# A change to a kernel

A Trainium2 kernel in raw Bass. Each change is traced through the code before it is run; then its result is given, and at the end why.

## The inputs

From the reference program:

~~~python
D_MODEL = 2048
BATCH = 1
SEQ = 256
DEPTH = 1
GLA_HEADS = 4
GLA_DK = 128
GLA_DV = 256
GLA_RANK = 16
GLA_GATE_TEMP = 16.0
GLA_CHUNK = 64
GLA_K = GLA_HEADS * GLA_DK
GLA_V = GLA_HEADS * GLA_DV
MOBA_HEADS = 8
MOBA_HD = 128
MOBA_W = MOBA_HEADS * MOBA_HD
MOBA_BLOCK = 256
MOBA_TOPK = 3
MOBA_QCHUNK = 32
IN_SIZES = (GLA_K, GLA_K, GLA_V, GLA_V, GLA_RANK, MOBA_W, MOBA_W, MOBA_W, D_MODEL, D_MODEL)
IN_WIDTH = sum(IN_SIZES)
FFN_DIM = 5632
CONV_WIDTH = 3
N_MOD = 6
EPS = 1e-6
kernel_name = "hybrid_gla_moba_convffn_block"
_drawn_inputs = setup_inputs
def setup_inputs(seed: int = 0) -> dict:
    key = jax.random.key(seed)
    ks = jax.random.split(key, 20)
    D, L = D_MODEL, DEPTH
    def w(k, shape, fan_in, s=1.0):
        return jax.random.normal(k, shape, jnp.float32) * (s * fan_in ** -0.5)
    def gain(k, shape):
        return 1.0 + 0.05 * jax.random.normal(k, shape, jnp.float32)
    return {
        "x": jax.random.normal(ks[0], (BATCH, SEQ, D), jnp.float32),
        "c": jax.random.normal(ks[1], (BATCH, D), jnp.float32),
        "w_ada": w(ks[2], (L, D, N_MOD * D), D, 0.5),
        "b_ada": 0.02 * jax.random.normal(ks[3], (L, N_MOD * D), jnp.float32),
        "g_pre_mix": gain(ks[4], (L, D)),
        "w_in": w(ks[5], (L, D, IN_WIDTH), D),
        "w_alpha_up": w(ks[6], (L, GLA_RANK, GLA_K), GLA_RANK),
        "b_alpha": 0.1 * jax.random.normal(ks[7], (L, GLA_K), jnp.float32),
        "g_gla_head": gain(ks[8], (L, GLA_DV)),
        "w_gla_out": w(ks[9], (L, GLA_V, D), GLA_V),
        "w_moba_out": w(ks[10], (L, MOBA_W, D), MOBA_W),
        "w_o": w(ks[11], (L, D, D), D),
        "g_post_mix": gain(ks[12], (L, D)),
        "g_pre_ffn": gain(ks[13], (L, D)),
        "w_up": w(ks[14], (L, D, 2 * FFN_DIM), D),
        "w_conv": w(ks[15], (L, CONV_WIDTH, 2 * FFN_DIM), CONV_WIDTH),
        "b_conv": 0.02 * jax.random.normal(ks[16], (L, 2 * FFN_DIM), jnp.float32),
        "w_down": w(ks[17], (L, FFN_DIM, D), FFN_DIM),
        "g_post_ffn": gain(ks[18], (L, D)),
    }
def setup_inputs(seed=0):
    import zlib
    import numpy as np
    out = dict(_drawn_inputs(seed))
    spreads = {}
    factors = {'b_alpha': 4.361,
     'g_gla_head': 4.412,
     'g_post_mix': 3.842,
     'g_pre_ffn': 2.85,
     'b_conv': 7.648,
     'g_post_ffn': 4.078}
    for name, (base, spread) in spreads.items():
        noise = np.random.default_rng([zlib.crc32(name.encode()), seed]).standard_normal(out[name].shape)
        drawn = base * np.exp(spread * noise) if base else spread * noise
        out[name] = __import__('jax').numpy.asarray(drawn.astype(out[name].dtype))
    for name, factor in factors.items():
        out[name] = (out[name] * factor).astype(out[name].dtype)
    return out
~~~

## The kernel

This version passes the check below. Parts that the changes do not touch are left out, as marked.

~~~python
import concourse.bass as bass
from concourse import mybir
from contextlib import ExitStack
F32 = mybir.dt.float32
F32R = mybir.dt.float32r
U8 = mybir.dt.uint8
ALU = mybir.AluOpType
ACT = mybir.ActivationFunctionType
AX = mybir.AxisListType
ds = bass.ds
P = 128
KB = 1024
def layer_kernel(nc, x, c, w_ada, b_ada, g_pre_mix, w_in, w_alpha_up, b_alpha, g_gla_head, w_gla_out,
                 w_moba_out, w_o, g_post_mix, g_pre_ffn, w_up, w_conv, b_conv, w_down, g_post_ffn, out):
    TOK, D = x.shape[1], x.shape[2]
    TT = TOK // P
    KT = D // P
    FFN = w_down.shape[1]
    FT = FFN // P
# ... lines 20 to 27 left out
    CW = 2048
# ... lines 29 to 35 left out
    HEAD_N, MERGE_N = 12, 16
    UP_ITERS = FFN // 256
    W_LOW = 24
    W_HEAD = 33
    W_MERGE = W_HEAD + HEADS * HEAD_N
    W_WO = W_MERGE + MERGE_N
    W_UP = W_WO + KT
    W_DOWN = W_UP + 4 * UP_ITERS
# ... lines 44 to 61 left out
    M_SH1, M_SC1, M_GT1, M_SH2, M_SC2, M_GT2 = range(6)
# ... lines 63 to 76 left out
    with ctx:
# ... lines 78 to 83 left out
        lo = at("lo", 0, [4, CW], F32R)
        hi = at("hi", 32, [4, CW], F32R)
        hT = at("hT", 64, [KT, 2 * TOK], F32R)
# ... lines 87 to 94 left out
        mods = at("mods", 99.25, [6, KT])
        ccol = at("ccol", 99.625, [KT])
        scol = at("scol", 99.6875, [KT])
        stat = at("stat", 99.75, [48])
# ... lines 99 to 102 left out
        yt = at("yt", 100, [TT, D])
        junk2 = at("junk2", 116, [D])
        h32b = at("h32b", 124, [2, 4, P])
# ... lines 106 to 109 left out
        asp = at("asp", 116, [4, 2 * TOK], F32R)
# ... lines 111 to 117 left out
        x2 = at("x2", 132, [TT, D])
# ... lines 119 to 146 left out
        mT = at("mT", 160, [KT, 2 * TOK], F32R)
        G1 = at("G1", 192, [D])
        aT = at("aT", 160, [FT, TOK])
        ps = ctx.enter_context(nc.psum_tensor("ps", [P, 8, 512], F32))
        COL_PRE1, COL_PRE2, COL_GH, COL_CONV = 96, 128, 160, 162
        COL_CB = COL_CONV + 3 * 2 * FT
        def sems(names):
            return [sem(n) for n in names.split()]
        c_in, x_in, rows_in, gate_in, xr_in, bias_in, g1_in, g2_in = sems("c_in x_in rows_in gate_in xr_in bias_in g1_in g2_in")
        arr = sems("arr0 arr1 arr2 arr3")
        unit_in = sems("unit_in0 unit_in1 unit_in2 unit_in3 unit_in4 unit_in5 unit_in6 unit_in7")
        ada_in = sems("ada_in0 ada_in1")
        hi_done, lo_done, used = sems("hi_done lo_done used")
        pool_step, dve_step, act_step, conv_step = sems("pool_step dve_step act_step conv_step")
        unit_done, ada_used, acc_zero, mod_done, mods_ready, part_read = sems(
            "unit_done ada_used acc_zero mod_done mods_ready part_read")
# ... lines 163 to 169 stand in the diff
        cross, evac, vm_evac = sems("cross evac vm_evac")
        e_ready, exp_done, level_ready, gram_done, select_done, a01_done = sems(
            "e_ready exp_done level_ready gram_done select_done a01_done")
        av_done, ot_done, sq_done, ss_done, rs_done, tanh_done, og_f = sems(
            "av_done ot_done sq_done ss_done rs_done tanh_done og_f")
        qk_done, nb_ready, p_ready, pn_ready, pt_done, ptc_done, pv_done, om_f = sems(
            "qk_done nb_ready p_ready pn_ready pt_done ptc_done pv_done om_f")
        oo_hi, oo_ready, sig_done, gated_y, m_done, mt_done, mt_hi, mt_ready = sems(
            "oo_hi oo_ready sig_done gated_y m_done mt_done mt_hi mt_ready")
        g_done, g_ready = sems("g_done g_ready")
        y_done, ysq, ysum, ysqrt, y_read, x2_ready, x2n_ready = sems("y_done ysq ysum ysqrt y_read x2_ready x2n_ready")
        cross5, up_ready, cb_done, conv_g, gelu_done, conv_done = sems("cross5 up_ready cb_done conv_g gelu_done conv_done")
        a_hi, a_ready, out_ready, out_done = sems("a_hi a_ready out_ready out_done")
# ... lines 183 to 186 left out
            return (5 * I + g + 1) % 2
        def og_tile(t):
            return t if t < 4 else t + 4
        def om_tile(t):
            return t + 4 if t < 4 else t + 8
        def merge_bank(c, branch):
            return (2, 0)[branch] if c % 2 == 0 else (4, 6)[branch]
        def mt_bank(c):
            return 0 if c % 2 == 0 else 6
# ... lines 196 to 201 stand in the diff
                sp.dma_start(dst, src).then_inc(arr[w % 4], 16)
            def grid(w, n):
                return raw[:, w % 4, :].rearrange("p (k n) -> p k n", n=n)
            def load_grid(w, src, k0, kn, col, n):
                for j in range(2):
                    a, b = kn * j // 2, kn * (j + 1) // 2
                    fill(w, grid(w, n)[:, a:b, :], src[:, k0 + a:k0 + b, col:col + n])
            def load_head(I, n):
                w = W_HEAD + HEAD_N * I + n
# ... lines 211 to 219 left out
            def load_row(w, src, kt):
                for j in range(2):
                    fill(w, raw[:, w % 4, 1024 * j:1024 * (j + 1)], src[:, kt, 1024 * j:1024 * (j + 1)])
# ... lines 223 to 231 left out
            for w in range(W_HEAD):
                if w >= 4:
                    sp.wait_ge(used, w - 3)
# ... lines 235 to 244 left out
            for I in range(HEADS):
                for n in range(HEAD_N):
                    sp.wait_ge(used, W_HEAD + HEAD_N * I + n - 3)
                    load_head(I, n)
            for m, (cb, branch, half) in enumerate(MERGE):
                sp.wait_ge(used, W_MERGE + m - 3)
                load_grid(W_MERGE + m, wmo if branch else wgo, 4 * half, 4, 512 * cb, 512)
            for kt in range(KT):
                sp.wait_ge(used, W_WO + kt - 3)
                load_row(W_WO + kt, wo, kt)
                if kt == 4:
                    sp.wait_ge(oo_ready, 4)
                    sp.dma_start(x2[:, :, :], x_v).then_inc(xr_in, 16)
            with sp.Fori(0, UP_ITERS) as i:
                for n in range(4):
                    w = W_UP + n
                    sp.wait_ge(used, 4 * i + w - 3)
# ... lines 262 to 264 left out
            with sp.Fori(0, FT // 4) as i:
                for n in range(4):
                    w = W_DOWN + n
                    sp.wait_ge(used, 4 * i + w - 3)
                    for j in range(2):
                        fill(w, raw[:, w % 4, 1024 * j:1024 * (j + 1)], wdn[:, ds(4 * i + n, 1), 1024 * j:1024 * (j + 1)])
            for tt in range(TT):
                for half in range(2):
                    cs = slice(1024 * half, 1024 * (half + 1))
                    sp.wait_ge(out_ready, 2 * tt + half + 1)
                    sp.dma_start(out_v[:, tt, cs], yo[:, tt, cs]).then_inc(out_done, 16)
            sp.wait_ge(out_done, 32 * TT)
        @block.gpsimd
        def _(pool):
# ... lines 279 to 312 left out
            for u in range(8 * KT):
# ... lines 314 to 322 left out
                if u == 6 * KT + 2:
                    bias_row(6, acc_a)
                    pool.wait_ge(h2_ready, 8)
# ... lines 326 to 332 left out
        def _(act):
            steps = [0]
            def link(ins):
                steps[0] += 1
                ins.then_inc(act_step, 1)
                act.wait_ge(act_step, steps[0])
# ... lines 339 to 356 left out
            for tt in range(TT):
                act.activation(junk[:, :], xn[:, tt, :], ACT.Square, accum_out=stat[:, tt:tt + 1]).then_inc(xsq, 1)
                act.wait_ge(xsq, tt + 1)
            act.activation(stat[:, 2:4], stat[:, 0:2], ACT.Sqrt, scale=1.0 / D, bias=eps[:, :]).then_inc(xsqrt, 1)
            for b in range(8):
                act.wait_ge(xt_done, b + 1)
                act.activation(xT[:, 2 * b:2 * b + 2, TOK:], ps[:, (b + 2) % 8, :].rearrange("p (k t) -> p k t", k=2), ACT.Copy).then_inc(xt_read, 1)
            def h_part(q):
                act.wait_ge(mods_ready, q + 1)
# ... lines 366 to 369 left out
                for j in range(2):
                    k = 4 * q + j
                    ins = act.activation(h32[:, j, :], xT[:, k, TOK:], ACT.Identity,
                                         bias=mods[:, M_SH1, k:k + 1], scale=mods[:, M_SC1, k:k + 1])
                ins.then_inc(h_act, 1)
                act.wait_ge(h_act, q + 1)
                act.activation(hT[:, 4 * q:4 * q + 2, 0:TOK], h32[:, 0:2, :], ACT.Copy).then_inc(h_hi, 1)
                act.wait_ge(h_dve, q + 1)
                act.activation(hT[:, 4 * q + 2:4 * q + 4, 0:TOK], h32[:, 2:4, :], ACT.Copy).then_inc(h_hi, 1)
# ... lines 379 to 382 left out
            def gate_out(w):
                q, s = gate_at(w)
                if w != W_LOW and gate_copied(q, s):
                    cb, pair = GATE_CB[q][s], GATE_PAIR[q][s]
                    act.wait_ge(used, w + 1)
                    act.activation(GA[:, cb // 4, :, 512 * (cb % 4):512 * (cb % 4 + 1)], ps[:, 2 * pair:2 * pair + 2, :],
                                   ACT.Copy).then_inc(gate_copy, 1)
            for w in range(W_HEAD):
# ... lines 391 to 393 left out
                if w == W_LOW:
                    act.wait_ge(used, w + 1)
                    act.activation(galow_x[0:RANK, :], ps[0:RANK, 7, TOK:], ACT.Copy).then_inc(low_x, 1)
                if w < W_LOW and w % 8 == 6 and w // 8 < 3:
                    h_part(w // 8 + 1)
                if w == W_LOW + 2:
# ... lines 400 to 403 left out
                    act.activation(zabs[:, :, :], zabs[:, :, :], ACT.Ln, bias=1.0).then_inc(z_ln, 1)
            def tail(prev, n):
                if n == 0:
                    for hd in range(2):
                        act.wait_ge(pt_done, 2 * prev + hd + 1)
                        act.activation(pT[:, hd, :], ps[:, 6 + hd, 0:3 * P], ACT.Copy).then_inc(ptc_done, 1)
                    act.wait_ge(ss_done, prev + 1)
                    act.activation(rs[:, :], ps[:, 5, 0:TOK], ACT.Sqrt, scale=1.0 / DV, bias=eps[:, :]).then_inc(rs_done, 1)
                    act.wait_ge(evac, 5 * prev + 5)
                    act.activation(tg[:, :, :], grt[:, :, :], ACT.Tanh, scale=0.5).then_inc(tanh_done, 1)
                if n == 2:
                    t = om_tile(2 * prev)
                    act.wait_ge(pv_done, prev + 1)
                    act.activation(oo[:, t:t + 2, :], ps[:, 6:8, 0:TOK], ACT.Copy).then_inc(om_f, 1)
            def branch_hi(chunk):
                cs = slice(4 * chunk, 4 * chunk + 4)
                act.activation(og_om[:, cs, 0:TOK], oo[:, cs, :], ACT.Copy).then_inc(oo_hi, 1)
            for I in range(HEADS):
                for n in range(HEAD_N):
                    w = W_HEAD + HEAD_N * I + n
                    if I == HEADS - 1 and n == HEAD_N - 1:
                        act.wait_ge(used, w)
# ... lines 426 to 429 left out
                    if n in (1, 3, 5, 9, 11):
                        g = n // 2 if n < 6 else (n - 3) // 2
                        b = 2 * group_pair(I, g)
                        act.wait_ge(used, w + 1)
                        if g == 0:
                            if I:
                                act.wait_ge(evac, 5 * I - 1)
                            act.activation(tmp[:, 0, 0, :], ps[:, b, TOK:], ACT.Copy, scale=SCALE).then_inc(cross, 1)
                            act.activation(tmp[:, 0, 1, :], ps[:, b + 1, TOK:], ACT.Copy).then_inc(cross, 1)
                        elif g == 3:
                            act.activation(vmv[:, :, :], ps[:, b:b + 2, :], ACT.Copy).then_inc(vm_evac, 1)
                        else:
# ... lines 442 to 444 left out
                            act.activation(tmp[:, slot, :, :], ps[:, b:b + 2, TOK:], ACT.Copy).then_inc(cross, 1)
# ... lines 446 to 448 left out
                    if n == 3:
                        act.wait_ge(gram_done, 9 * I + 2)
                        act.activation(A[:, 1, :], ps[:, 5, 0:P], ACT.Copy).then_inc(a01_done, 1)
# ... lines 452 to 454 left out
                    if n == 9:
                        act.wait_ge(nb_ready, I + 1)
                        for hd in range(2):
                            for qt in range(TT):
                                v = ssb[:, hd, TOK * qt:TOK * (qt + 1)]
                                j = 2 * hd + qt
                                act.activation(v, v, ACT.Exp, scale=SCALE, bias=stat[:, 20 + j:21 + j],
                                               accum_out=stat[:, 24 + j:25 + j]).then_inc(p_ready, 1)
                    if n == 11:
                        act.wait_ge(av_done, I + 1)
                        act.activation(ot[:, :, :], ps[:, 4, :].rearrange("p (e t) -> p e t", e=2), ACT.Copy).then_inc(ot_done, 1)
# ... lines 466 to 471 left out
            def merged_hi(cb):
                act.wait_ge(mt_done, cb + 1)
                b = mt_bank(cb)
                act.activation(mT[:, 4 * cb:4 * cb + 4, 0:TOK], ps[:, b:b + 2, :].rearrange("p b (k t) -> p (b k) t", k=2),
                               ACT.Copy).then_inc(mt_hi, 1)
# ... lines 477 to 483 left out
                    branch_hi(2)
                if m == 2:
                    act.wait_ge(om_f, HEADS)
                    branch_hi(3)
                if m in (3, 4, 6, 8):
                    gate_sigmoid({3: 0, 4: 1, 6: 2, 8: 3}[m])
            for kt in range(KT - 3):
                split_hi(W_WO + kt + 3)
# ... lines 492 to 502 stand in the diff
                act.activation(stat[:, 4 + tt:5 + tt], stat[:, 4 + tt:5 + tt], ACT.Sqrt, scale=1.0 / D, bias=eps[:, :]).then_inc(ysqrt, 1)
            def x2_factor(tt):
                act.wait_ge(x2_ready, tt + 1)
# ... lines 506 to 531 stand in the diff
                act.wait_ge(used, 4 * i + W_UP + n + 1)
                act.wait_ge(conv_done, q + 2)
                act.activation(cv[:, :, :], ps[:, 2 * g:2 * g + 2, TOK:], ACT.Copy).then_inc(cross5, 1)
                act.wait_ge(up_ready, q + 1)
                for ct in range(2):
                    f = 2 * i + FT * g + ct
                    act.activation(cv[:, ct, :], up[:, ct, 2:], ACT.Identity, scale=cols[:, ds(f + COL_CONV + 4 * FT, 1)],
                                   bias=cols[:, ds(f + COL_CB, 1)]).then_inc(cb_done, 1)
                if g == 1:
                    act.wait_ge(conv_g, i + 1)
                    act.activation(cv[:, :, :], cv[:, :, :], ACT.Gelu_apprx_tanh).then_inc(gelu_done, 1)
            def act_hi(kt, k):
                act.activation(asp[:, k, 0:TOK], aT[:, ds(kt, 1), :], ACT.Copy).then_inc(a_hi, 1)
            def up_pass(i, last):
                for n in range(4):
# ... lines 547 to 553 left out
                    act.activation(hi[:, w % 4, :], raw[:, w % 4, :], ACT.Copy).then_inc(hi_done, 1)
# ... lines 555 to 557 left out
            def down_step(i, n, split):
                w = W_DOWN + n
                act.wait_ge(used, 4 * i + w + 1)
                act_hi(4 * i + n + 4, n)
                if split:
                    act.wait_ge(arr[(w + 3) % 4], 32 * i + fills(w + 3))
                    act.activation(hi[:, (w + 3) % 4, :], raw[:, (w + 3) % 4, :], ACT.Copy).then_inc(hi_done, 1)
            with act.Fori(0, FT // 4 - 1) as i:
                for n in range(4):
                    down_step(i, n, True)
            split_hi(W_DOWN + FT - 1)
# ... lines 569 to 571 left out
        def _(dve):
            steps = [0]
            def link(ins, wait=True):
                ins.then_inc(dve_step, 1)
                steps[0] += 1
                if wait:
                    linked()
                return steps[0]
            def linked(k=None):
                dve.wait_ge(dve_step, steps[0] if k is None else k)
            def split_lo(w):
                dve.wait_ge(hi_done, w + 1)
                dve.tensor_tensor(lo[:, w % 4, :], raw[:, w % 4, :], hi[:, w % 4, :].bitcast(F32), ALU.subtract).then_inc(lo_done, 1)
            def head_unit(u):
# ... lines 586 to 588 left out
                if t == 0:
                    ins = dve.tensor_scalar(a, adar[:, u % 8, :], scol[:, 0:1], None, ALU.mult)
# ... lines 591 to 613 left out
            def shift_and_scale(q):
# ... lines 615 to 618 left out
                dve.scalar_tensor_tensor(mods[:, M_SC1, qs], mods[:, M_SC1, qs], 1.0, cols[:, COL_PRE1 + 4 * q:COL_PRE1 + 4 * q + 4],
                                         ALU.add, ALU.mult).then_inc(mods_ready, 1)
                dve.wait_ge(mods_ready, q + 1)
# ... lines 622 to 628 left out
            def h_lo(q):
                for j in range(2):
                    ks = slice(4 * q + 2 * j, 4 * q + 2 * j + 2)
                    dve.wait_ge(h_hi, 2 * q + j + 1)
                    dve.tensor_tensor(hT[:, ks, TOK:], h32[:, 2 * j:2 * j + 2, :], hT[:, ks, 0:TOK].bitcast(F32), ALU.subtract).then_inc(h_ready, 1)
            dve.memset(stat[:, 11:12], 0.0).then_inc(conv_done, 2)
# ... lines 635 to 638 left out
            link(dve.tensor_copy(cols[:, 0:426], ps[:, 0, 0:426]), wait=False)
            link(dve.tensor_copy(cols[:, 426:NCOL], ps[:, 1, 0:NCOL - 426]))
            link(dve.tensor_scalar(cols[:, COL_GH:COL_GH + 2], cols[:, COL_GH:COL_GH + 2], 0.5, None, ALU.mult), wait=False)
            dve.memset(stat[:, 12:13], 0.0).then_inc(cols_read, 1)
# ... lines 643 to 646 left out
            for tt in range(TT):
                dve.tensor_scalar(xn[:, tt, :], xn[:, tt, :], stat[:, 2 + tt:3 + tt], None, ALU.mult).then_inc(xn_ready, 1)
# ... lines 649 to 734 left out
            def select(I, lv):
                bank = 4 if lv == 0 or lv % 2 else 5
                dve.copy_predicated(A[:, 0:3:2, :], mask8[:, lv, :].unsqueeze(1).to_broadcast([P, 2, P]),
                                    ps[:, bank, 0:TOK].rearrange("p (t i) -> p t i", t=2)).then_inc(select_done, 1)
            def evacuate(I, g, dst):
# ... lines 740 to 742 left out
                dve.tensor_tensor(dst, ps[:, b:b + 2, 0:TOK], tmp[:, slot, :, :], ALU.add).then_inc(evac, 1)
            def tail(prev, n):
                if n == 1:
                    dve.wait_ge(tanh_done, prev + 1)
                    dve.wait_ge(rs_done, prev + 1)
                    k = link(dve.reciprocal(rs[:, :], rs[:, :]), wait=False)
                    link(dve.scalar_tensor_tensor(tg[:, :, :], tg[:, :, :], 1.0, grt[:, :, :], ALU.add, ALU.mult), wait=False)
# ... lines 750 to 756 left out
            def branch_lo(chunk):
                cs = slice(4 * chunk, 4 * chunk + 4)
                dve.wait_ge(oo_hi, chunk + 1)
                dve.tensor_tensor(og_om[:, cs, TOK:], oo[:, cs, :], og_om[:, cs, 0:TOK].bitcast(F32), ALU.subtract).then_inc(oo_ready, 1)
            for I in range(HEADS):
                for n in range(HEAD_N):
# ... lines 763 to 765 left out
                    if n == 1:
                        b = 2 * group_pair(I, 0)
                        dve.wait_ge(cross, 5 * I + 1)
                        dve.scalar_tensor_tensor(qk[:, 0, :], ps[:, b, 0:TOK], SCALE, tmp[:, 0, 0, :],
                                                 ALU.mult, ALU.add).then_inc(evac, 1)
                        dve.wait_ge(cross, 5 * I + 2)
                        dve.tensor_tensor(qk[:, 1, :], ps[:, b + 1, 0:TOK], tmp[:, 0, 1, :], ALU.add).then_inc(evac, 1)
                    if n == 9:
# ... lines 774 to 778 left out
                        dve.tensor_scalar(stat[:, 20:24], stat[:, 16:20], -SCALE, None, ALU.mult).then_inc(nb_ready, 1)
                    if n == 2:
                        a_zero = link(dve.memset(A[:, 0:3:2, :], 0.0), wait=False)
# ... lines 782 to 784 left out
                    if 3 <= n <= 10:
# ... lines 786 to 790 left out
                        if n == 10:
                            dve.wait_ge(p_ready, 4 * I + 4)
                            link(dve.reciprocal(stat[:, 28:32], stat[:, 24:28]), wait=False)
# ... lines 794 to 812 left out
                    if n == 6:
                        dve.wait_ge(mod_done, 4 + I + 1)
                        dve.tensor_copy(modsf[:, M_SH2 * KT + 8 * I:M_SH2 * KT + 8 * I + 8], ps[:, 6, 0:8]).then_inc(part_read, 1)
# ... lines 816 to 822 left out
            def merged(cb):
                cs = slice(512 * cb, 512 * (cb + 1))
                ba, bb = merge_bank(cb, 0), merge_bank(cb, 1)
                dve.wait_ge(sig_done, 2 * cb + 2)
                dve.tensor_tensor(GA[:, 0, :, cs], GA[:, 0, :, cs], ps[:, ba:ba + 2, :], ALU.mult).then_inc(gated_y, 1)
                dve.tensor_tensor(GA[:, 1, :, cs], GA[:, 1, :, cs], ps[:, bb:bb + 2, :], ALU.mult).then_inc(gated_y, 1)
                dve.wait_ge(gated_y, 2 * cb + 2)
                dve.tensor_tensor(GA[:, 0, :, cs], GA[:, 0, :, cs], GA[:, 1, :, cs], ALU.add).then_inc(m_done, 1)
            def merged_lo(cb):
                dve.wait_ge(mt_hi, cb + 1)
                b = mt_bank(cb)
                dve.tensor_tensor(mT[:, 4 * cb:4 * cb + 4, TOK:], ps[:, b:b + 2, :].rearrange("p b (k t) -> p (b k) t", k=2),
                                  mT[:, 4 * cb:4 * cb + 4, 0:TOK].bitcast(F32), ALU.subtract).then_inc(mt_ready, 1)
            for m in range(MERGE_N):
# ... lines 837 to 844 left out
                if m in (5, 7, 11, 15):
                    dve.wait_ge(used, w + 1)
# ... lines 847 to 851 left out
            def gate_row(k, G, bank, sem_in):
                cs = slice(1024 * (k % 2), 1024 * (k % 2 + 1))
                dve.wait_ge(g_done, k + 1)
                dve.wait_ge(sem_in, 16)
                dve.tensor_tensor(G[:, cs], ps[:, bank:bank + 2, :].rearrange("p b n -> p (b n)"), G[:, cs], ALU.mult).then_inc(g_ready, 1)
            for kt in range(KT - 3):
                if kt == 0:
                    gate_row(0, G1, 4, g1_in)
                split_lo(W_WO + kt + 3)
                if kt == 0:
                    merged_lo(3)
                    gate_row(1, G1, 4, g1_in)
                if kt == 2:
                    zero_acc(6)
                if kt == 4:
                    link(dve.tensor_tensor(mods[:, M_SH2:M_GT2, :], mods[:, M_SH2:M_GT2, :],
                                           cols[:, M_SH2 * KT:5 * KT].rearrange("p (m k) -> p m k", m=2), ALU.add))
                    dve.scalar_tensor_tensor(mods[:, M_SC2, :], mods[:, M_SC2, :], 1.0, cols[:, COL_PRE2:COL_PRE2 + KT],
                                             ALU.add, ALU.mult).then_inc(mods_ready, 1)
            def factor(branch, tt):
                dve.wait_ge(ysq, 8 * branch + 4 * tt + 4)
                dve.reduce_sum(stat[:, 4 + tt:5 + tt], stat[:, 32 + 4 * tt:36 + 4 * tt], AX.X).then_inc(ysum, 1)
                dve.wait_ge(ysqrt, TT * branch + tt + 1)
# ... lines 875 to 881 stand in the diff
                gated(0, tt, yt, G1)
                factor(0, tt)
                dve.wait_ge(y_read, 4 * tt + 4)
                dve.scalar_tensor_tensor(x2[:, tt, :], yt[:, tt, :], stat[:, 4 + tt:5 + tt], x2[:, tt, :],
                                         ALU.mult, ALU.add).then_inc(x2_ready, 1)
# ... lines 887 to 920 stand in the diff
                dve.wait_ge(a_hi, kt + 1)
                dve.tensor_tensor(asp[:, k, TOK:], aT[:, ds(kt, 1), :], asp[:, k, 0:TOK].bitcast(F32), ALU.subtract).then_inc(a_ready, 1)
            def row_unit(part, first, i, s):
                u0 = KT * part - 2 * first
                dve.wait_ge(ada_in[s], i * 16 + (8 * u0 + 16))
                dve.wait_ge(bias_in, 16 * (part - 3))
                dve.wait_ge(ada_used, 2 * i + (u0 + s))
                dve.scalar_tensor_tensor(acc_a[:, :], ada[:, s, :], scol[:, ds(2 * i + (s - 2 * first), 1)], acc_a[:, :],
                                         ALU.mult, ALU.add).then_inc(ada_used, 1)
            def up_pass(i, last=False, row=None, sums=None):
                for n in range(4):
# ... lines 932 to 934 left out
                    if n % 2 == 1:
# ... lines 936 to 938 left out
                        dve.tensor_tensor(up[:, :, 2:], ps[:, 2 * g:2 * g + 2, 0:TOK], cv[:, :, :], ALU.add).then_inc(up_ready, 1)
                        for ct in range(2):
                            f = 2 * i + FT * g + ct
                            dve.wait_ge(cb_done, 2 * q + ct + 1)
                            dve.scalar_tensor_tensor(cv[:, ct, :], up[:, ct, 1:TOK + 1], cols[:, ds(f + COL_CONV + 2 * FT, 1)],
                                                     cv[:, ct, :], ALU.mult, ALU.add).then_inc(conv_step, 1)
                        dve.wait_ge(conv_step, 4 * i + 2 * g + 2)
                        dst = cv if g else ub
                        for ct in range(2):
                            f = 2 * i + FT * g + ct
                            ins = dve.scalar_tensor_tensor(dst[:, ct, :], up[:, ct, 0:TOK], cols[:, ds(f + COL_CONV, 1)],
                                                           cv[:, ct, :], ALU.mult, ALU.add)
                        ins.then_inc(conv_g if g else conv_done, 1)
                        if g:
                            dve.wait_ge(gelu_done, i + 1)
                            dve.tensor_tensor(aT[:, ds(2 * i, 2), :], cv[:, :, :], ub[:, :, :], ALU.mult).then_inc(conv_done, 1)
                    dve.wait_ge(hi_done, 4 * i + (W_UP + n + UP_HEAD + 1))
                    k = (W_UP + n + UP_HEAD) % 4
                    dve.tensor_tensor(lo[:, k, :], raw[:, k, :], hi[:, k, :].bitcast(F32), ALU.subtract).then_inc(lo_done, 1)
# ... lines 958 to 972 left out
            with dve.Fori(0, FT // 4 - 1) as i:
                for n in range(4):
                    act_lo(4 * i + 4 + n, n)
                    k = (W_DOWN + n + 3) % 4
                    dve.wait_ge(hi_done, 4 * i + (W_DOWN + n + 4))
                    dve.tensor_tensor(lo[:, k, :], raw[:, k, :], hi[:, k, :].bitcast(F32), ALU.subtract).then_inc(lo_done, 1)
            split_lo(W_DOWN + FT - 1)
            dve.wait_ge(g_ready, 4)
            for tt in range(TT):
                gated(1, tt, yo, G2)
                factor(1, tt)
                dve.wait_ge(y_read, 8 + 4 * tt + 4)
                for half in range(2):
                    cs = slice(1024 * half, 1024 * (half + 1))
                    dve.scalar_tensor_tensor(yo[:, tt, cs], yo[:, tt, cs], stat[:, 4 + tt:5 + tt], x2[:, tt, cs],
                                             ALU.mult, ALU.add).then_inc(out_ready, 1)
        @block.tensor
        def _(pe):
            def mm(out_, lhsT, rhs, start=True, stop=True):
                return pe.matmul(out_, lhsT, rhs, start=start, stop=stop)
            def weights_still(k, acts, k0, kn, bank, remainders, before=None):
                for j in range(8):
                    if before:
                        before(k0 + j)
                    for ct in range(2):
                        mm(ps[:, bank + ct, :], hi[:, k, 256 * j + P * ct:256 * j + P * (ct + 1)], acts[:, k0 + j, :], k0 + j == 0, False)
                pe.wait_ge(lo_done, remainders)
                for j in range(8):
                    for ct in range(2):
                        ins = mm(ps[:, bank + ct, TOK:], lo[:, k, 256 * j + P * ct:256 * j + P * (ct + 1)], acts[:, k0 + j, 0:TOK],
                                 False, k0 + j == kn - 1)
                return ins
            def tokens_still(k, acts, k0, bank, first, last, remainders, before=None):
                for j in range(4):
                    if before:
                        before(k0 + j)
                    for tt in range(TT):
                        w_hi = hi[:, k, 512 * j:512 * (j + 1)]
                        mm(ps[:, bank + tt, :], acts[:, k0 + j, P * tt:P * (tt + 1)], w_hi, first and j == 0, False)
                        mm(ps[:, bank + tt, :], acts[:, k0 + j, TOK + P * tt:TOK + P * (tt + 1)], w_hi, False, False)
                pe.wait_ge(lo_done, remainders)
                for j in range(4):
                    for tt in range(TT):
                        ins = mm(ps[:, bank + tt, :], acts[:, k0 + j, P * tt:P * (tt + 1)], lo[:, k, 512 * j:512 * (j + 1)], False, last and j == 3)
                return ins
            def one_row_tile(k, acts, first, last_, tt, remainders, blocks=range(4)):
                a_hi_, a_lo_ = acts[:, P * tt:P * (tt + 1)], acts[:, TOK + P * tt:TOK + P * (tt + 1)]
                for b in blocks:
                    mm(ps[:, 4 * tt + b, :], a_hi_, hi[:, k, 512 * b:512 * (b + 1)], first, False)
                    mm(ps[:, 4 * tt + b, :], a_lo_, hi[:, k, 512 * b:512 * (b + 1)], False, False)
                pe.wait_ge(lo_done, remainders)
# ... lines 1024 to 1029 stand in the diff
            pe.transpose(ps[:, 0, 96:162], rows[0:66, 1, :], ident[0:66, 0:66])
            nc_ = 2 * FT
            for j in range(3):
                pe.transpose(ps[:, 0, COL_CONV + nc_ * j:COL_CONV + nc_ * (j + 1)], rows[0:nc_, 2 + j, :], ident[0:nc_, 0:nc_])
            pe.transpose(ps[:, 1, 0:nc_], rows[0:nc_, 5, :], ident[0:nc_, 0:nc_]).then_inc(colsT, 1)
            pe.wait_ge(xn_ready, TT)
            for b in range(8):
                if b == 6:
                    pe.wait_ge(cols_read, 1)
# ... lines 1039 to 1044 left out
            def first_sums(q):
                pe.wait_ge(unit_done, KT * q + KT)
                for j in range(8):
                    ins = mm(ps[:, 6, 8 * q + j:8 * q + j + 1], acc0[:, q % 2, j // 4, P * (j % 4):P * (j % 4 + 1)], ones[:, 0:1])
# ... lines 1049 to 1051 left out
            for w in range(W_HEAD):
                q, s = gate_at(w)
                if w == W_LOW:
                    pe.wait_ge(hi_done, w + 1)
                    for k in range(KT):
                        if k >= 12 and k % 2 == 0:
                            pe.wait_ge(h_ready, k // 2 + 1)
                        mm(ps[:, 7, :], hi[:, w % 4, P * k:P * (k + 1)], hT[:, k, :], k == 0, False)
                    pe.wait_ge(lo_done, w + 1)
                    for k in range(KT):
                        ins = mm(ps[:, 7, TOK:], lo[:, w % 4, P * k:P * (k + 1)], hT[:, k, 0:TOK], False, k == KT - 1)
                    ins.then_inc(used, 1)
# ... lines 1064 to 1074 left out
                tokens_still(w % 4, hT, 4 * q, 2 * GATE_PAIR[q][s], fresh, q == 3 or not gate_stays(q, s), w + 1,
                             h_is_ready if s == 0 else None).then_inc(used, 1)
                if q < 3 and s == 6:
                    first_sums(q + 1)
                if w == W_LOW + 2:
                    pe.wait_ge(low_ready, 1)
                    pe.wait_ge(gate_in, 32)
                    for tt in range(TT):
                        ins = mm(ps[:, 6 + tt, :], galow[0:RANK + 1, P * tt:P * (tt + 1)], walpha[0:RANK + 1, :])
                    ins.then_inc(z_done, 1)
                if w == W_LOW + 6:
                    pe.wait_ge(la_ready, 1)
                    for h in range(HEADS):
                        for tt in range(TT):
                            col = TOK * (h % 2) + P * tt
                            ins = mm(ps[:, 6 + h // 2, col:col + P], loga[:, tt, P * h:P * (h + 1)], tri[:, :])
                    ins.then_inc(tri_done, 1)
            def gram(I, p):
                bank = 4 if p % 2 else 5
                pe.wait_ge(level_ready, 8 * I + p + 1)
                if p == 0:
                    mm(ps[:, 5, 0:P], Mb[:, 0, 0:P], Mb[:, 0, P:]).then_inc(gram_done, 1)
# ... lines 1097 to 1108 left out
            def tail(prev, n):
                if n == 0:
# ... lines 1111 to 1118 left out
                    mm(ps[:, 5, 0:TOK], ones[:, :], sq[:, 1, :], False, True).then_inc(ss_done, 1)
# ... lines 1120 to 1125 left out
            for I in range(HEADS):
                for n in range(HEAD_N):
# ... lines 1128 to 1139 left out
                    if g == 3:
                        tokens_still(w % 4, hT, 4 * (n - 6), b, n == 6, n == 9, w + 1).then_inc(used, 1)
                    else:
                        weights_still(w % 4, hT, 8 * (n % 2), KT, b, w + 1).then_inc(used, 1)
# ... lines 1144 to 1184 left out
            for m, (cb, branch, half) in enumerate(MERGE):
# ... lines 1186 to 1203 left out
                pe.wait_ge(oo_ready, branch + 2 * half + 1)
                pe.wait_ge(hi_done, w + 1)
                tokens_still(w % 4, og_om, 4 * branch + 8 * half, merge_bank(cb, branch), half == 0, half == 1, w + 1).then_inc(used, 1)
# ... lines 1207 to 1209 left out
            def row_sums(acc, bank):
                for b in range(2):
                    ins = mm(ps[:, bank + b, :], ones[:, :], acc[:, 512 * b:512 * (b + 1)])
                ins.then_inc(g_done, 1)
            for kt in range(KT):
                k = (W_WO + kt) % 4
                pe.wait_ge(hi_done, W_WO + kt + 1)
                pe.wait_ge(mt_ready, kt // 4 + 1)
                if kt == 0:
                    pe.wait_ge(mt_ready, 3)
                    pe.wait_ge(gated_y, 5)
                if kt < 3:
                    one_row_tile(k, mT[:, kt, :], kt == 0, False, 0, W_WO + kt + 1)
                if kt == 0:
# ... lines 1224 to 1226 left out
                if kt == 1:
                    merged_T(3)
                if kt == 2:
                    pe.wait_ge(ada_used, 6 * KT)
                    pe.wait_ge(g_ready, 1)
                    row_sums(acc_b, 4)
                    pe.wait_ge(mt_ready, 4)
                    one_row_tile(W_WO % 4, mT[:, 0, :], True, False, 1, W_WO + 1, (2, 3))
                    pe.wait_ge(g_ready, 2)
                    one_row_tile(W_WO % 4, mT[:, 0, :], True, False, 1, W_WO + 1, (0, 1)).then_inc(used, 1)
                    for j in (1, 2):
                        one_row_tile((W_WO + j) % 4, mT[:, j, :], False, False, 1, W_WO + j + 1).then_inc(used, 1)
# ... lines 1239 to 1266 stand in the diff
                        pe.wait_ge(conv_done, 2 * i + n // 2 + 1)
                    pe.wait_ge(hi_done, 4 * i + W_UP + n + 1)
                    g = n // 2
                    weights_still((W_UP + n) % 4, hT, 8 * (n % 2), KT, 2 * g, 4 * i + W_UP + n + 1,
                                  h2_is_ready if n < 2 else None).then_inc(used, 1)
                    if sums is not None and n == 1:
                        pe.wait_ge(ada_used, KT * sums + KT)
                        row_sums(acc_a, 4 if sums == 6 else 6)
            with pe.Fori(0, 8) as i:
# ... lines 1276 to 1282 left out
            def down_wait(i, n):
                pe.wait_ge(hi_done, 4 * i + W_DOWN + n + 1)
                pe.wait_ge(a_ready, 4 * i + n + 1)
            for n in range(4):
                k = (W_DOWN + n) % 4
# ... lines 1288 to 1290 left out
                one_row_tile(k, asp[:, n, :], n == 0, False, 1, W_DOWN + n + 1)
                if n == 0:
                    pe.wait_ge(up_ready, 2 * UP_ITERS)
                one_row_tile(k, asp[:, n, :], n == 0, False, 0, W_DOWN + n + 1).then_inc(used, 1)
            with pe.Fori(1, FT // 4 - 1) as i:
                for n in range(4):
                    down_wait(i, n)
                    one_row_tile((W_DOWN + n) % 4, asp[:, n, :], False, False, 0, 4 * i + W_DOWN + n + 1)
                    one_row_tile((W_DOWN + n) % 4, asp[:, n, :], False, False, 1, 4 * i + W_DOWN + n + 1).then_inc(used, 1)
            for tt in range(TT):
# ... lines 1301 to 1308 stand in the diff
    import numpy as np
    import concourse.bacc as bacc
    from concourse.bass_utils import run_bass_kernel_spmd
    nc = bacc.Bacc("TRN2", target_bir_lowering=False, num_devices=1)
    arrays, args = {}, []
    for name in _INS:
        a = np.ascontiguousarray(inputs[name])
        arrays[f"in_{name}"] = a
# ... lines 1317 to 1321 left out
~~~

## The check

Each version is built for the chip and then run in the instruction-level simulator with its race detector on. The run must end, and the outputs must be finite and agree with the reference within bounds. A version can fail by a data race, a semaphore race, a deadlock, NaN or inf, wrong values, a read of memory that it has not written, or a refusal by the build. The simulator fills memory that was never written with NaN and refuses most reads of bytes that still belong to an earlier tile.

## Change 1, to the kernel above

~~~diff
--- before.py
+++ after.py
@@ -163,7 +163,7 @@
         scol_ready, xsq, xsqrt, xn_ready, colsT, cols_read = sems("scol_ready xsq xsqrt xn_ready colsT cols_read")
         xt_done, xt_read, h_act, h_dve, h_hi, h_ready = sems("xt_done xt_read h_act h_dve h_hi h_ready")
         x2t_done = sems("x2t_even x2t_odd")
-        h2_even, h2_odd, h2_hi, h2_ready = sems("h2_even h2_odd h2_hi h2_ready")
+        h2_act, h2_hi, h2_ready = sems("h2_act h2_hi h2_ready")
         gate_copy, gate_add = sems("gate_copy gate_add")
         low_x, low_ready, z_done, z_abs, z_ln, la_ready, tri_done, bT_ready = sems(
             "low_x low_ready z_done z_abs z_ln la_ready tri_done bT_ready")
@@ -196,6 +196,13 @@
         def h2_place(b):
             return 4 * (b // 2), b % 2, ((0, 2, 3, 6), (1, 4, 5, 7))[b % 2][b // 2]
         UP_HEAD = 3
+        H2_ACT, H2_DVE = (0, 1, 4, 5, 7), (2, 3, 6)
+        H2_LO = (0, 2, 1, 3, 4, 5, 6, 7)
+        h2_seq = [max(H2_LO.index(2 * g), H2_LO.index(2 * g + 1)) + 1 for g in range(4)]
+        def y_bank_done(branch, tt, b):
+            if branch == 0 and tt == 1 and b == 3:
+                return used, W_WO + KT
+            return y_done, 7 * branch + 4 * tt + b + 1
         @block.sync
         def _(sp):
             def fill(w, dst, src):
@@ -492,11 +499,8 @@
                 if kt == 0:
                     merged_hi(3)
             def y_factor(branch, tt, junk_):
-                if branch == 0 and tt == 1:
-                    act.wait_ge(used, W_WO + KT)
-                else:
-                    act.wait_ge(y_done, branch + tt + 1)
                 for b in range(4):
+                    act.wait_ge(*y_bank_done(branch, tt, b))
                     act.activation(junk_[:, 512 * b:512 * (b + 1)], ps[:, 4 * tt + b, :], ACT.Square,
                                    accum_out=stat[:, 32 + 4 * tt + b:33 + 4 * tt + b]).then_inc(ysq, 1)
                 act.wait_ge(ysum, TT * branch + tt + 1)
@@ -506,26 +510,31 @@
                 act.activation(yt[:, tt, :], x2[:, tt, :], ACT.Square, accum_out=stat[:, 6 + tt:7 + tt]).then_inc(xsq, 1)
                 act.wait_ge(xsq, TT + tt + 1)
                 act.activation(stat[:, 6 + tt:7 + tt], stat[:, 6 + tt:7 + tt], ACT.Sqrt, scale=1.0 / D, bias=eps[:, :]).then_inc(xsqrt, 1)
+            def h2_block(b):
+                k0, tt, bank = h2_place(b)
+                n = H2_ACT.index(b)
+                act.wait_ge(x2t_done[tt], b // 2 + 1)
+                if n:
+                    act.wait_ge(h2_ready, H2_LO.index(H2_ACT[n - 1]) + 1)
+                for j in range(4):
+                    ins = act.activation(h32b[:, 0, j, :], ps[:, bank, P * j:P * (j + 1)], ACT.Identity,
+                                         bias=mods[:, M_SH2, k0 + j:k0 + j + 1], scale=mods[:, M_SC2, k0 + j:k0 + j + 1])
+                ins.then_inc(h2_act, 1)
+                act.wait_ge(h2_act, n + 1)
+                act.activation(hT[:, k0:k0 + 4, P * tt:P * (tt + 1)], h32b[:, 0, :, :], ACT.Copy).then_inc(h2_hi, 1)
             y_factor(0, 0, junk2)
+            x2_factor(0)
             split_hi(W_UP)
-            x2_factor(0)
             y_factor(0, 1, junk2)
+            act.wait_ge(mods_ready, 5)
+            h2_block(0)
+            x2_factor(1)
+            h2_block(1)
+            h2_block(4)
+            h2_block(5)
             split_hi(W_UP + 1)
-            x2_factor(1)
+            h2_block(7)
             split_hi(W_UP + 2)
-            act.wait_ge(mods_ready, 5)
-            for b in range(8):
-                k0, tt, bank = h2_place(b)
-                if b % 2 == 0:
-                    act.wait_ge(x2t_done[0], b // 2 + 1)
-                    if b:
-                        act.wait_ge(h2_ready, b - 1)
-                    for j in range(4):
-                        ins = act.activation(h32b[:, 0, j, :], ps[:, bank, P * j:P * (j + 1)], ACT.Identity,
-                                             bias=mods[:, M_SH2, k0 + j:k0 + j + 1], scale=mods[:, M_SC2, k0 + j:k0 + j + 1])
-                    ins.then_inc(h2_even, 1)
-                act.wait_ge(h2_odd if b % 2 else h2_even, b // 2 + 1)
-                act.activation(hT[:, k0:k0 + 4, P * tt:P * (tt + 1)], h32b[:, b % 2, :, :], ACT.Copy).then_inc(h2_hi, 1)
             def up_tasks(i, n):
                 g = (n - 1) // 2
                 q = 2 * i + g
@@ -875,7 +884,7 @@
                 link(dve.reciprocal(stat[:, 4 + tt:5 + tt], stat[:, 4 + tt:5 + tt]))
             def gated(branch, tt, dst, gate):
                 for b in range(4):
-                    dve.wait_ge(ysq, 8 * branch + 4 * tt + b + 1)
+                    dve.wait_ge(*y_bank_done(branch, tt, b))
                     dve.tensor_tensor(dst[:, tt, 512 * b:512 * (b + 1)], ps[:, 4 * tt + b, :], gate[:, 512 * b:512 * (b + 1)],
                                       ALU.mult).then_inc(y_read, 1)
             def mixed(tt):
@@ -887,34 +896,46 @@
             def normed(tt):
                 dve.wait_ge(xsqrt, tt + 2)
                 link(dve.reciprocal(stat[:, 6 + tt:7 + tt], stat[:, 6 + tt:7 + tt]))
-                dve.tensor_scalar(yt[:, tt, :], x2[:, tt, :], stat[:, 6 + tt:7 + tt], None, ALU.mult).then_inc(x2n_ready, 1)
+                for b in range(4):
+                    cs = slice(512 * b, 512 * (b + 1))
+                    dve.tensor_scalar(yt[:, tt, cs], x2[:, tt, cs], stat[:, 6 + tt:7 + tt], None, ALU.mult).then_inc(x2n_ready, 1)
+            def h2_scale(b):
+                k0, tt, bank = h2_place(b)
+                dve.wait_ge(x2t_done[tt], b // 2 + 1)
+                for j in range(4):
+                    ins = dve.tensor_scalar(h32b[:, 1, j, :], ps[:, bank, P * j:P * (j + 1)], mods[:, M_SC2, k0 + j:k0 + j + 1],
+                                            mods[:, M_SH2, k0 + j:k0 + j + 1], ALU.mult, ALU.add)
+                link(ins)
+            def h2_lo(b):
+                k0, tt, bank = h2_place(b)
+                s = b in H2_DVE
+                if s:
+                    link(dve.tensor_copy(hT[:, k0:k0 + 4, P * tt:P * (tt + 1)], h32b[:, 1, :, :]))
+                else:
+                    dve.wait_ge(h2_hi, H2_ACT.index(b) + 1)
+                dve.tensor_tensor(hT[:, k0:k0 + 4, TOK + P * tt:TOK + P * (tt + 1)], h32b[:, 1 if s else 0, :, :],
+                                  hT[:, k0:k0 + 4, P * tt:P * (tt + 1)].bitcast(F32), ALU.subtract).then_inc(h2_ready, 1)
             dve.wait_ge(xr_in, 16)
             dve.wait_ge(g_ready, 2)
             mixed(0)
+            normed(0)
             split_lo(W_UP)
-            normed(0)
+            dve.wait_ge(mods_ready, 5)
             mixed(1)
+            h2_lo(0)
+            h2_scale(2)
+            normed(1)
+            h2_lo(2)
+            h2_lo(1)
+            h2_scale(3)
+            h2_lo(3)
+            h2_lo(4)
+            h2_lo(5)
             split_lo(W_UP + 1)
-            normed(1)
+            h2_scale(6)
+            h2_lo(6)
+            h2_lo(7)
             split_lo(W_UP + 2)
-            def h2_scale(b):
-                k0, tt, bank = h2_place(b)
-                dve.wait_ge(x2t_done[1], b // 2 + 1)
-                if b > 1:
-                    dve.wait_ge(h2_ready, b - 1)
-                for j in range(4):
-                    ins = dve.tensor_scalar(h32b[:, 1, j, :], ps[:, bank, P * j:P * (j + 1)], mods[:, M_SC2, k0 + j:k0 + j + 1],
-                                            mods[:, M_SH2, k0 + j:k0 + j + 1], ALU.mult, ALU.add)
-                ins.then_inc(h2_odd, 1)
-            dve.wait_ge(mods_ready, 5)
-            h2_scale(1)
-            for b in range(8):
-                k0, tt, bank = h2_place(b)
-                dve.wait_ge(h2_hi, b + 1)
-                dve.tensor_tensor(hT[:, k0:k0 + 4, TOK + P * tt:TOK + P * (tt + 1)], h32b[:, b % 2, :, :],
-                                  hT[:, k0:k0 + 4, P * tt:P * (tt + 1)].bitcast(F32), ALU.subtract).then_inc(h2_ready, 1)
-                if b % 2 == 1 and b + 2 < 8:
-                    h2_scale(b + 2)
             link(dve.memset(up[:, :, 0:2], 0.0))
             linked()
             def act_lo(kt, k):
@@ -1024,6 +1045,14 @@
                 for b in blocks:
                     ins = mm(ps[:, 4 * tt + b, :], a_hi_, lo[:, k, 512 * b:512 * (b + 1)], False, last_)
                 return ins
+            def last_row_tile(k, acts, tt, remainders, freed=None):
+                a_hi_, a_lo_ = acts[:, P * tt:P * (tt + 1)], acts[:, TOK + P * tt:TOK + P * (tt + 1)]
+                pe.wait_ge(lo_done, remainders)
+                for b in range(4):
+                    w_hi = hi[:, k, 512 * b:512 * (b + 1)]
+                    mm(ps[:, 4 * tt + b, :], a_hi_, w_hi, False, False)
+                    mm(ps[:, 4 * tt + b, :], a_lo_, w_hi, False, False)
+                    mm(ps[:, 4 * tt + b, :], a_hi_, lo[:, k, 512 * b:512 * (b + 1)], False, True).then_inc(freed if freed and b == 3 else y_done, 1)
             pe.wait_ge(pool_step, 4)
             pe.wait_ge(rows_in, 160)
             pe.transpose(ps[:, 0, 0:96], rows[0:96, 0, :], ident[0:96, 0:96])
@@ -1239,28 +1268,28 @@
                 if 3 <= kt < KT - 4:
                     one_row_tile(k, mT[:, kt, :], False, False, 0, W_WO + kt + 1)
                     one_row_tile(k, mT[:, kt, :], False, False, 1, W_WO + kt + 1).then_inc(used, 1)
-                if kt >= KT - 4:
-                    ins = one_row_tile(k, mT[:, kt, :], False, kt == KT - 1, 0, W_WO + kt + 1)
-            ins.then_inc(y_done, 1)
-            for kt in range(KT - 4, KT):
-                one_row_tile((W_WO + kt) % 4, mT[:, kt, :], False, kt == KT - 1, 1, W_WO + kt + 1).then_inc(used, 1)
+                if KT - 4 <= kt < KT - 1:
+                    one_row_tile(k, mT[:, kt, :], False, False, 0, W_WO + kt + 1)
+            last_row_tile((W_WO + KT - 1) % 4, mT[:, KT - 1, :], 0, W_WO + KT)
+            for kt in range(KT - 4, KT - 1):
+                one_row_tile((W_WO + kt) % 4, mT[:, kt, :], False, False, 1, W_WO + kt + 1).then_inc(used, 1)
+            last_row_tile((W_WO + KT - 1) % 4, mT[:, KT - 1, :], 1, W_WO + KT, used)
             def normed_T(b):
                 k0, tt, bank = h2_place(b)
+                pe.wait_ge(x2n_ready, 4 * tt + b // 2 + 1)
                 for j in range(4):
                     ins = pe.transpose(ps[:, bank, P * j:P * (j + 1)], yt[:, tt, P * (k0 + j):P * (k0 + j + 1)], ident[:, :])
                 ins.then_inc(x2t_done[tt], 1)
-            pe.wait_ge(x2n_ready, 1)
-            pe.wait_ge(y_read, 4)
             for b in (0, 2, 4):
                 normed_T(b)
-            pe.wait_ge(y_read, 8)
+            pe.wait_ge(ysq, 7)
+            pe.wait_ge(y_read, 7)
             normed_T(6)
-            pe.wait_ge(x2n_ready, 2)
             for b in (1, 3, 5, 7):
                 normed_T(b)
             def h2_is_ready(k):
                 if k % 4 == 0:
-                    pe.wait_ge(h2_ready, k // 2 + 2)
+                    pe.wait_ge(h2_ready, h2_seq[k // 4])
             def up_pass(i, sums=None):
                 for n in range(4):
                     if n % 2 == 0:
@@ -1301,8 +1330,9 @@
                 for n in range(4):
                     if tt == 0:
                         down_wait(FT // 4 - 1, n)
-                    ins = one_row_tile((W_DOWN + n) % 4, asp[:, n, :], False, n == 3, tt, W_DOWN + FT - 4 + n + 1)
-                ins.then_inc(y_done, 1)
+                    if n < 3:
+                        one_row_tile((W_DOWN + n) % 4, asp[:, n, :], False, False, tt, W_DOWN + FT - 4 + n + 1)
+                last_row_tile((W_DOWN + 3) % 4, asp[:, 3, :], tt, W_DOWN + FT)
 _INS = ["x", "c", "w_ada", "b_ada", "g_pre_mix", "w_in", "w_alpha_up", "b_alpha", "g_gla_head", "w_gla_out",
         "w_moba_out", "w_o", "g_post_mix", "g_pre_ffn", "w_up", "w_conv", "b_conv", "w_down", "g_post_ffn"]
 def kernel(**inputs):
~~~

### Trace

1. Hunks in order.
- Semaphores: `h2_even`, `h2_odd` go and `h2_act` comes.
- Tables `H2_ACT`, `H2_DVE`, `H2_LO`, `h2_seq`, and `y_bank_done`.
- ACT `y_factor`: waits per bank.
- ACT tail: x2 factors moved earlier, `h2_block` for blocks 0,1,4,5,7, slot 0 of `h32b`.
- DVE `gated`: waits on `y_bank_done` instead of `ysq`.
- DVE `normed`: four quarter writes of `yt`, four `x2n_ready` per tt.
- DVE h2 part: blocks 2,3,6 wholly on DVE, slot 1 of `h32b`.
- PE `last_row_tile`: increments per bank.
- PE: last wo tiles, `normed_T` waits, `h2_is_ready`, end of the down pass.

2. Does `y_bank_done` count rightly? Branch 0, tt 0 gives `y_done` 1..4. In tt 1, banks 0..2 give 5..7, and b=3 goes to `used`. Branch 1 begins at 7+1=8 and ends at 7+4+3+1=15. The down end calls `last_row_tile` with `freed=None`, adding 8, for 15 in all. The counts agree.

3. Is `used` still right? kt 12,13,14 increment it in the tt 1 loop, and `last_row_tile(..., 1, ..., used)` adds one at b==3, reaching W_WO+16. TensorE matmuls complete in program order, as the Trainium skill's TensorE page states, so this value covers bank 7. SP needs `used` W_WO+13 before filling W_UP, which the kt=12 tile gives. Slots of kt 13..15 are still held. Exactly one increment remains per unit.

4. Accumulation in `last_row_tile`: all three matmuls per bank have start False, and the last has stop True. Every bank was opened at kt=0 (or n=0 in the down pass). `lo_done` is awaited before any matmul. `hi_done` for kt=15 was awaited in the loop, since kt=15 still passes `pe.wait_ge(hi_done, W_WO + kt + 1)`. For the down pass, `down_wait(..., 3)` runs in tt 0 before the tile. Sums are only reordered.

5. ACT/DVE handshake at the start. ACT squares tt 0 (`ysq` 4), then waits `ysum` 1. DVE runs gated, then factor waits `ysq` 4, sums, and waits `ysqrt` 1. Then comes `x2_ready` 1. ACT `x2_factor(0)` gives `xsqrt` 2, and DVE `normed(0)` waits tt+2=2. DVE `split_lo(W_UP)` needs ACT `split_hi(W_UP)`, which follows `x2_factor(0)` and needs only `used` W_WO+13. PE does not wait on this DVE work to get there. Then ACT `y_factor(0,1)` pairs with DVE `mixed(1)`. No cycle.

6. `mods_ready` 5: four from `shift_and_scale`, one from DVE at kt==4, earlier in DVE's own stream. Both waits can be met.

7. Is anything lost by removing `ysq` from `gated`? ACT Square and DVE `tensor_tensor` can now both read bank 4tt+b as soon as its matmul completes. No bytes are written, so there is no ordinary data race. The Trainium skill's PSUM page does say that ScalarE and VectorE reads of one bank and quadrant at the same time collide on silicon. The formerly awaited `ysq` put DVE one bank behind. This is a real exposure on the chip. Whether the simulator's detector counts read against read is not shown by a printed line, so it stays open as a risk.

8. PE writes after those two readers. `normed_T(0)` writes bank 0 after `x2n_ready` 1. That follows factor (`ysq` 4) and `dve.wait_ge(y_read, 4)` inside `mixed(0)`, so both readers of banks 0..3 are finished. Blocks 2 and 4 use banks 2 and 3. Block 6 writes bank 6, which is tt 1, b=2: `ysq` 4+3=7 and `y_read` 7, both awaited. Blocks 1,3,5,7 use banks 1,4,5,7 after `x2n_ready` 5. That follows `normed(1)`, hence all `ysq` 8 and `y_read` 8. Closed by those waits.

9. Quarter waits: `4 * tt + b // 2 + 1` for b=2 gives 2, covering columns 512..1023, and k0=4 reads columns 512..1023. For b=7, 4+3+1=8, columns 1536..2047. Right.

10. `yt` reuse: ACT writes it as square scratch after `x2_ready`, so DVE's read has completed. DVE overwrites after `xsqrt`. Both are ordered. `junk2` (116..124 KiB) does not meet `h32b` (124..128) or `yt` (100..116).

11. h2 sequence, first trips. ACT block 0: `x2t_done[0]` 1, slot 0 write, `h2_act` 1, copy, `h2_hi` 1. DVE `h2_lo(0)` waits 1 and gives `h2_ready` 1. DVE scale 2 waits `x2t_done[0]` 2 and links. DVE `normed(1)` waits `xsqrt` 3 from ACT `x2_factor(1)`, placed before ACT block 1, so no cycle. `h2_lo(2)` copies with a linked wait, so its read-back is safe, and gives `h2_ready` 2. ACT block 1 waits `h2_ready` 1 and `x2t_done[1]` 1, and PE reaches that through `x2n_ready` 5. `h2_lo(1)` waits `h2_hi` 2 and gives 3.

12. Middle and last. DVE scale 3 and lo 3 give `h2_ready` 4. ACT block 4 waits index(1)+1=3, `h2_hi` 3; lo 4 gives 5. ACT block 5 waits 5, `h2_hi` 4; lo 5 gives 6. Then `split_hi`/`split_lo(W_UP+1)`. DVE scale 6 waits `x2t_done[0]` 4; lo 6 gives 7. ACT block 7 waits index(5)+1=6, `h2_hi` 5; lo 7 gives 8. The pool's `h2_ready` 8 is met.

13. Slot 1 reuse on DVE: the old wait on `h2_ready` before `h2_scale` is gone. The `h2_lo(2)` subtract reads slot 1, then one more DVE subtract, then scale 3 overwrites it. No awaited value covers `h2_ready` 2 here. The PSUM page says DVE's queue is strict FIFO, and the Vector page that the next op starts only when the pipe has emptied. Its stale-data warning concerns reading after writing, and this is the reverse direction. So the data is safe by engine order, though a stricter detector could object. For scale 6, `h2_hi` 4 rests on `h2_ready` 5, which covers lo 3 (value 4) by waits.

14. PE reads: `h2_seq` = max(0,2)+1=3, max(1,3)+1=4, 6, 8. Increments come in DVE order, so these cover both tt of each k group. Up banks 0 and 1 start at k=0 with `h2_ready` 3, by which blocks 0 and 1 have been read. Banks 2,3 come at n=2, after `h2_ready` 8. Safe.

15. Operands: `tensor_scalar` from PSUM with `[P,1]` scalars existed before. `tensor_copy` to `hT` F32R in SBUF is legal. The h2 blocks fit their old buffers. The left-out ACT lines choosing the branch 1 scratch cannot be checked against `yo`.

16. Weighing: no deadlock, miscount or unwritten read was found. The riskiest new access is the shared reading of y banks by ACT and DVE. Its values are ordered after the matmul by `y_bank_done`, and later writes are closed by `pe.wait_ge(ysq, 7)`, `pe.wait_ge(y_read, 7)` and the `x2n_ready` chain. The unwaited slot 1 reuse comes second. If either is flagged, the failure would be B. The forecast leans to a pass.

Verdict before the run: it passes the check (chance of passing: 62 in 100).

### Result

The version failed with a data race.

~~~text
PsumBankConflict: PSUM bank conflict (core 0): Activation READ(ps) and the earlier DVE READ(ps) both use PSUM bank 0, partitions 0-31, and nothing orders them: the earlier instruction is DVE instruction #606 and engine Activation is only synchronized with DVE instructions through #605.
Prior Instruction I-3258 : DVE TensorTensor wait:S[y_done]>=1 out=[dt.float32@yt_67_set:[[4096, 128], [1, 512]]] in=[dt.float32@ps_set:[[4096, 128], [1, 512]], dt.float32@G1_112_set:[[2048, 128], [1, 512]]] op=AluOpType.mult  update:S[y_read]++1
Current Instruction I-1618 : ACT Activation wait:S[y_done]>=1 out=[dt.float32@junk2_68_set:[[2048, 128], [1, 512]], dt.float32@stat_63_set+32:[[48, 128], [1, 1]]] in=[dt.float32@ps_set:[[4096, 128], [1, 512]], 0, 1, 0] func=ActivationFunctionType.Square  update:S[ysq]++1
~~~

## Trying a fix

Step 7 found this exposure: the DVE TensorTensor I-3258 and ACT Square I-1618 both wait only for `y_done` 1 and read bank 0. Replacing the `ysq` wait in `gated` set it off, for every bank in both branches; restoring that wait orders the readers.

~~~diff
--- before.py
+++ after.py
@@ -885,5 +885,5 @@
             def gated(branch, tt, dst, gate):
                 for b in range(4):
-                    dve.wait_ge(*y_bank_done(branch, tt, b))
+                    dve.wait_ge(ysq, 8 * branch + 4 * tt + b + 1)
                     dve.tensor_tensor(dst[:, tt, 512 * b:512 * (b + 1)], ps[:, 4 * tt + b, :], gate[:, 512 * b:512 * (b + 1)],
                                       ALU.mult).then_inc(y_read, 1)
~~~

Each Square now completes before DVE reads its bank, and it already follows that bank's last matmul. ACT issues all four squares before waiting for `ysum`, so no cycle arises, and the counts stay unchanged. The per-bank release by TensorE remains. The main doubt is a second fault hidden behind the first: the reuse of slot 1 in `h2_scale` without a wait, which rests on DVE order. Chance of passing: 80 in 100.

The patched version failed with a data race.

~~~text
RaceCondition: Single-core race (core 0)
WRITE(h32b_69) without proper synchronization with prior op READ(h32b_69) which is DVE instruction #637, but this WRITE is only synchronized with DVE instructions through #636.
Prior Instruction I-3314 : DVE TensorTensor wait:S[dve_step]>=58 out=[dt.float32r@hT_52_set+2304:[[8192, 128], [512, 4], [1, 128]]] in=[dt.float32@h32b_69_set+512:[[1024, 128], [1, 512]], dt.float32@hT_52_set+2048:[[8192, 128], [512, 4], [1, 128]]] op=AluOpType.subtract  update:S[h2_ready]++1
[cut]
~~~

### A second try, on top of the first

The first fault is gone and another that it hid now shows. The printed message ends before its current instruction. Its prior one, DVE #637 (I-3314), reads `h32b` at offset 512, slot 1, and writes `hT` at 2304 = 4 * 512 + 256, so it is the subtract of `h2_lo(2)`. The overwrite is likely the first write of `h2_scale(3)`: DVE is synchronized through #636 only, and `h2_lo(1)` waits for `h2_hi` 2, which rests on `h2_ready` 1. The change dropped the old `h2_ready` wait from `h2_scale`; step 13 trusted queue order instead. Each scale must wait for the subtracts issued before it. `H2_LO.index(b)` counts exactly those: 1, 3 and 6 for blocks 2, 3 and 6.

~~~diff
--- before.py
+++ after.py
@@ -903,4 +903,5 @@
                 k0, tt, bank = h2_place(b)
                 dve.wait_ge(x2t_done[tt], b // 2 + 1)
+                dve.wait_ge(h2_ready, H2_LO.index(b))
                 for j in range(4):
                     ins = dve.tensor_scalar(h32b[:, 1, j, :], ps[:, bank, P * j:P * (j + 1)], mods[:, M_SC2, k0 + j:k0 + j + 1],
~~~

The waits for 1, 3 and 6 count only increments of earlier DVE subtracts, so they cannot deadlock and leave no issued increment uncounted. They order both reuses of slot 1. Slot 0 is already closed, since each later `h2_block` waits for the subtract of the block before it. What remains is a further fault in the later phases, likely none by the printed lines, though some buffer places are left out. Chance of passing: 87 in 100.

The patched version passed the check.

The runs confirm both faults: restoring the `ysq` wait exposed the slot 1 reuse, and the second patch then passed (the patched version was not run on a chip). The two patches together remove both, with slightly more order than needed. The reuse at scale 6 was already ordered, as step 13 says, and the wait of block 2 guards no earlier slot 1 reader. Given up: DVE multiplying a y bank while ACT squares it.

## Why change 1 failed

The rule that decides the case is the one on the Trainium skill's PSUM page: ScalarE and VectorE must not read one bank and quadrant at once, and the check enforces it. Until the change, DVE's wait for the Square's own increment kept them apart.

The second fault has its own rule: between two compute instructions on VectorE the check does not take queue order as ordering a write after an earlier read of the same bytes.

A chip would be harmed where two reads of a y bank overlap: the PSUM page measured `PSUM_COLLISION`, status 1004, and mostly wrong data for colliding readers. Here both engines are released by one matmul's increment, so overlap is likely (not run).

The trace in hindsight. Step 7 found the place, then left the matter open, because no printed line showed that the detector counts read against read. With both waits equal, the exposure was certain by the page's rule, and failure was the better forecast.

Step 16 then leaned to a pass on orders that are true but do not part the two readers. `y_bank_done` orders each reader after the matmul, not the readers against each other, and the later `ysq` 7 and `y_read` 7 waits protect only PE's write.

Step 4 closes with a slip that does not touch the result: within each bank the three additions keep their old order, and only matmuls of different banks change places.

Step 13's second suspicion, slot 1 reuse without a wait, was rightly raised, and the second run showed that the check objects to it. The printed message ends before the writing instruction; that it belongs to scale 3 is inferred from the order of the waits. The step closed the chip side on FIFO order and the pipe's drain. The drain half was overstated: the VectorE page also says that a next op that is not held starts earlier. The patched version adds `dve.wait_ge(h2_ready, H2_LO.index(b))`, which gives the check the order it asks for. Harm on a chip from this reuse is not shown: the stale data that the VectorE page measured is a read after a write, and here a write follows a read with another subtract between, so this second patch may do no more than satisfy the check.

To carry over. When a change replaces a wait on another engine's progress with a wait on the producer, check whether both consumers now read the same PSUM bank and quadrant unordered: ScalarE and VectorE reads collide even without a write. When it drops a wait before a buffer is reused on one engine, look for another wait that covers the last read.
